# A change to a kernel

A Trainium2 kernel in Tile. Each change is traced through the code before it is run; then its result is given, and at the end why.

## The inputs

From the reference program:

~~~python
D_MODEL = 1024
BATCH = 1
SEQ = 2048
DEPTH = 2
DEC_BATCH = 1
DEC_SEQ = 32
PAST_LEN = 512
CHUNK = 64
HEAD_DIM = 64
ATTN_SCALE = HEAD_DIM ** -0.5
POOL_WINDOWS = (2, 4, 8, 16)
N_POOL_GROUPS = 4
C_POOL = D_MODEL // 2
POOL_GROUP = C_POOL // N_POOL_GROUPS
POOL_PAD = 15
SWA_HEADS = (D_MODEL // 2) // HEAD_DIM
SWA_KV_HEADS = 2
SWA_REP = SWA_HEADS // SWA_KV_HEADS
WINDOW = 128
SWA_NB = WINDOW // CHUNK
MIX_AB = C_POOL + SWA_HEADS * HEAD_DIM
AB_IN = MIX_AB + 2 * SWA_KV_HEADS * HEAD_DIM + MIX_AB
FOX_HEADS = D_MODEL // HEAD_DIM
MIX_C = FOX_HEADS * HEAD_DIM
C_IN = 4 * MIX_C + FOX_HEADS
QBLK = 128
FORGET_BIAS_INIT = 3.0
NORM_EPS = 1e-6
NEG_INF = -1e30
F32 = jnp.float32
kernel_name = 'chunk_causal_pool_swa_fox_hybrid_step'
_drawn_inputs = setup_inputs
def setup_inputs(seed: int = 0) -> dict:
    key = jax.random.key(seed)
    ks = jax.random.split(key, 24)
    nrm = lambda i, shape: jax.random.normal(ks[i], shape, F32)
    return {
        'x_prompt': nrm(0, (BATCH, SEQ, D_MODEL)),
        'x_sample': nrm(1, (DEC_BATCH, DEC_SEQ, D_MODEL)),
        'state_pool': nrm(2, (DEC_BATCH, POOL_PAD, C_POOL)),
        'cache_swa_k': nrm(3, (DEC_BATCH, WINDOW, SWA_KV_HEADS, HEAD_DIM)),
        'cache_swa_v': nrm(4, (DEC_BATCH, WINDOW, SWA_KV_HEADS, HEAD_DIM)),
        'cache_fox_k': nrm(5, (DEC_BATCH, PAST_LEN, FOX_HEADS, HEAD_DIM)),
        'cache_fox_v': nrm(6, (DEC_BATCH, PAST_LEN, FOX_HEADS, HEAD_DIM)),
        'cache_fox_logf': jax.nn.log_sigmoid(FORGET_BIAS_INIT + nrm(7, (DEC_BATCH, PAST_LEN, FOX_HEADS))),
        'norm0_g': 1.0 + 0.02 * nrm(8, (D_MODEL,)),
        'w_in0': nrm(9, (D_MODEL, AB_IN)) * D_MODEL ** -0.5,
        'w_pool': nrm(10, (N_POOL_GROUPS, POOL_GROUP, POOL_GROUP)) * POOL_GROUP ** -0.5,
        'pool_scale': 1.0 + 0.1 * nrm(11, (C_POOL,)),
        'swa_qn_g': 1.0 + 0.02 * nrm(12, (HEAD_DIM,)),
        'swa_kn_g': 1.0 + 0.02 * nrm(13, (HEAD_DIM,)),
        'swa_sinks': 0.5 * nrm(14, (SWA_HEADS,)),
        'w_out0': nrm(15, (MIX_AB, D_MODEL)) * MIX_AB ** -0.5,
        'norm1_g': 1.0 + 0.02 * nrm(16, (D_MODEL,)),
        'w_in1': nrm(17, (D_MODEL, C_IN)) * D_MODEL ** -0.5,
        'b_forget': FORGET_BIAS_INIT + 0.5 * nrm(18, (FOX_HEADS,)),
        'fox_qn_g': 1.0 + 0.02 * nrm(19, (HEAD_DIM,)),
        'fox_kn_g': 1.0 + 0.02 * nrm(20, (HEAD_DIM,)),
        'w_out1': nrm(21, (MIX_C, D_MODEL)) * MIX_C ** -0.5,
    }
def setup_inputs(seed=0):
    import zlib
    import numpy as np
    out = dict(_drawn_inputs(seed))
    spreads = {}
    factors = {'cache_fox_logf': 12.244,
     'norm0_g': 2.927,
     'swa_qn_g': 8.0,
     'swa_kn_g': 2.806,
     'swa_sinks': 64.0,
     'norm1_g': 2.798,
     'fox_qn_g': 8.0,
     'fox_kn_g': 2.944}
    for name, (base, spread) in spreads.items():
        noise = np.random.default_rng([zlib.crc32(name.encode()), seed]).standard_normal(out[name].shape)
        drawn = base * np.exp(spread * noise) if base else spread * noise
        out[name] = __import__('jax').numpy.asarray(drawn.astype(out[name].dtype))
    for name, factor in factors.items():
        out[name] = (out[name] * factor).astype(out[name].dtype)
    return out
~~~

## The kernel

This version passes the check below. Parts that the changes do not touch are left out, as marked.

~~~python
from contextlib import ExitStack
import concourse.bass as bass
import concourse.tile as tile
from concourse import mybir
from concourse.masks import make_identity
from concourse._compat import with_exitstack
F32 = mybir.dt.float32
F32R = mybir.dt.float32r
BF16 = mybir.dt.bfloat16
AF = mybir.ActivationFunctionType
ALU = mybir.AluOpType
AX = mybir.AxisListType
PSUM = bass.MemoryType.PSUM
P = 128
D = 1024
KT = D // P
NTOK = 2048
NS = 32
NALL = NTOK + NS
NT = NTOK // P
# ... lines 21 to 23 left out
HD = 64
PAST = 512
WIN = 128
# ... lines 27 to 31 left out
CW = 256
def f32(ap):
    return ap.bitcast(F32)
@with_exitstack
def hybrid_step_kernel(ctx: ExitStack, tc: tile.TileContext, *args):
    nc = tc.nc
    (x_prompt, x_sample, state_pool, cache_swa_k, cache_swa_v, cache_fox_k, cache_fox_v, cache_fox_logf,
     norm0_g, w_in0, w_pool, pool_scale, swa_qn_g, swa_kn_g, swa_sinks, w_out0,
     norm1_g, w_in1, b_forget, fox_qn_g, fox_kn_g, w_out1,
     yp, ys, pool_p, pool_s, swk_p, swv_p, swk_s, swv_s, fk_p, fv_p, fl_p, fk_s, fv_s, fl_s) = args
    xp = x_prompt.rearrange("o t d -> (o t) d")
    xs = x_sample.rearrange("o t d -> (o t) d")
    ypo = yp.rearrange("o t d -> (o t) d")
    yso = ys.rearrange("o t d -> (o t) d")
    fkp = fk_p.rearrange("o t h d -> (o t) (h d)")
    fvp = fv_p.rearrange("o t h d -> (o t) (h d)")
    fks = fk_s.rearrange("o t h d -> (o t) (h d)")
    fvs = fv_s.rearrange("o t h d -> (o t) (h d)")
    def pool_of(**kw):
# ... lines 51 to 59 stand in the diff
    h1T = dram([D, NALL], "h1T")
    q1 = dram([NS, D], "q1")
    k1 = dram([NS, D], "k1")
    v1 = dram([NS, D], "v1")
    qT = dram([16, 2, HD, NTOK], "qT")
    kT = dram([16, 2, HD, NTOK], "kT")
    vH = dram([NTOK, 16, 2 * HD], "vH")
    sg1T = dram([D, NALL], "sg1T")
    m1T = dram([D, NALL], "m1T")
    cT = dram([256, P], "cT")
    cS = dram([80, P], "cS")
    const = ctx.enter_context(pool_of(name="const", bufs=1))
    small = ctx.enter_context(pool_of(name="small", bufs=4))
# ... lines 73 to 78 left out
    ident = ctile([P, P], "ident")
    make_identity(nc, ident)
    identb = ctile([P, P], "identb", BF16)
    nc.vector.tensor_copy(identb, ident)
    maskb = ctile([P, P], "maskb", BF16)
    with pool_of(name="setup", bufs=1) as setup:
# ... lines 85 to 89 left out
    gqs = load_bcast(swa_qn_g, HD, "gqs")
    gks = load_bcast(swa_kn_g, HD, "gks")
    gqf = load_bcast(fox_qn_g, HD, "gqf")
    gkf = load_bcast(fox_kn_g, HD, "gkf")
    for t in (gqs, gqf):
        nc.vector.tensor_scalar_mul(t, t, -(HD ** -0.5))
# ... lines 96 to 100 left out
    fpre = ctile([P, NT, 16], "fpre")
    fpre_s = ctile([NS, 16], "fpre_s")
    mhs = ctile([P, KT, 2 * NS], "mhs", F32R)
    def rstd_of(ss, np_, n, count):
        v = small.tile([P, n], F32, name="rv", tag=f"rv{n}")[:np_]
        r = small.tile([P, n], F32, name="rr", tag=f"rr{n}")[:np_]
        t = small.tile([P, n], F32, name="rt", tag=f"rt{n}")[:np_]
# ... lines 108 to 114 left out
    def split(hi, lo, src, eng_hi, eng_lo):
        if eng_hi is nc.scalar:
            nc.scalar.copy(hi, src)
        else:
            eng_hi.tensor_copy(hi, src)
        eng_lo.tensor_tensor(out=lo, in0=src, in1=f32(hi), op=ALU.subtract)
    pending = []
    def store(dst, src, eng=None):
        pending.append((dst, src, eng or nc.sync))
    def flush(n=0):
        while len(pending) > n:
            dst, src, eng = pending.pop(0)
            eng.dma_start(dst, src)
    class Proj:
        def __init__(self, es, w, tagp, cw, side):
# ... lines 130 to 135 stand in the diff
            self.hs = self.hp.tile([P, KT, 2 * NS], F32R, name="hs", tag="hs")
        def at(self, which, tok, n):
            for (c0, w), t in zip(PIECES, self.h):
                if c0 <= tok and tok + n <= c0 + w:
                    return t[:, which, :, tok - c0:tok - c0 + n]
        def norm(self, xprompt, xsample, g):
            with pool_of(name="norm", bufs=1) as npool:
                gB = npool.tile([P, D], F32, name="gB", tag="gB")
                nc.sync.dma_start(gB, g.unsqueeze(0).to_broadcast([P, D]))
                for t in range(NT + 1):
                    n = P if t < NT else NS
                    xt = npool.tile([P, D], F32, name="xt", tag="xt", bufs=3)[:n]
                    nc.sync.dma_start(xt, xprompt[t * P:(t + 1) * P, :] if t < NT else xsample)
                    pst = self.pt.tile([P, KT, P], F32, name="hps", tag="hps")
                    ss = small.tile([P, 1], F32, name="ss", tag="ss")[:n]
                    nc.scalar.activation(self.at(1, t * P, n) if n == P else pst[:n], xt.rearrange(
                        "p (k t) -> p k t", k=KT), AF.Square, accum_out=ss)
# ... lines 153 to 160 left out
                    for kt in range(KT):
                        nc.tensor.transpose(ps[:, kt, :], hn[:, kt * P:(kt + 1) * P], ident[:n, :n])
                    hi = self.at(0, t * P, n)
                    lo = self.at(1, t * P, n)
                    nc.scalar.copy(hi, ps)
                    nc.vector.tensor_tensor(out=lo, in0=ps, in1=f32(hi), op=ALU.subtract)
                    if t == NT:
                        nc.scalar.copy(self.hs[:, :, 0:NS], f32(hi))
                        nc.scalar.copy(self.hs[:, :, NS:2 * NS], f32(lo))
        def load(self, srcT):
            with pool_of(name="hload", bufs=3) as lp:
                for c0, n in [(c0, P) for c0 in range(0, NTOK, P)] + [(NTOK, NS)]:
                    st = lp.tile([P, KT, P], F32, name="hst", tag="hst")[:, :, :n]
# ... lines 174 to 176 left out
                    split(hi, lo, st, nc.scalar, nc.vector)
                    if c0 == NTOK:
                        nc.scalar.copy(self.hs[:, :, 0:NS], f32(hi))
                        nc.scalar.copy(self.hs[:, :, NS:2 * NS], f32(lo))
        def weights(self, cols, fast=False):
            width = sum(n for _, n in cols)
            hi = self.wp.tile([P, KT, self.cw], F32R, name="whi", tag="whi")[:, :, :width]
            lo = self.wp.tile([P, KT, self.cw], F32R, name="wlo", tag="wlo")[:, :, :width]
            for k in range(KT):
                st = self.wp.tile([P, self.cw], F32, name="wst", tag="wst", bufs=3)[:, :width]
# ... lines 187 to 190 left out
                if fast:
                    split(hi[:, k], lo[:, k], st, nc.scalar, nc.vector)
                else:
                    split(hi[:, k], lo[:, k], st, nc.gpsimd, nc.gpsimd)
            return hi, lo
        def prefetch(self, plan, fast=False):
            self.plan = [list(c) for c in plan]
            self.ahead = self.weights(self.plan.pop(0), fast)
        def next_weights(self):
            cur = self.ahead
            self.ahead = self.weights(self.plan.pop(0)) if self.plan else None
            return cur
        def token_major(self, cols, evac, evac_s):
            whi, wlo = self.next_weights()
            width = sum(n for _, n in cols)
            per = 2 if 2 * width <= 512 else 1
            for t0 in range(0, NT, per):
                ps = self.pm.tile([P, 512], F32, name="pm", tag="pm")[:, :per * width].rearrange(
                    "p (t c) -> p t c", t=per)
                for j in range(per):
                    hi, lo = (self.at(k, (t0 + j) * P, P) for k in range(2))
                    i = 0
                    for kt in range(KT):
                        for a, b in ((hi, whi), (hi, wlo), (lo, whi)):
                            nc.tensor.matmul(ps[:, j, :], a[:, kt, :], b[:, kt, :], start=(i == 0),
                                             stop=(i == 3 * KT - 1))
                            i += 1
                had = len(pending)
                evac(ps, t0, per)
                flush(len(pending) - had)
            ps = self.pm.tile([P, 512], F32, name="pm", tag="pm")[:2 * NS, :width]
            i = 0
            for kt in range(KT):
# ... lines 224 to 230 stand in the diff
            flush()
        def col_chunk(self, whi, wlo, c, tch):
            c0, n = PIECES[tch]
            hi, lo = (self.at(k, c0, n) for k in range(2))
            ps = self.pm.tile([P, 512], F32, name="pm", tag="pm")[:, :n]
            i = 0
            for kt in range(KT):
                for a, b in ((whi, hi), (whi, lo), (wlo, hi)):
# ... lines 239 to 256 stand in the diff
        pj.pm = es.enter_context(pool_of(name="apm", bufs=4, space=PSUM))
        ev_es = ExitStack()
        pj.ev = ev_es.enter_context(pool_of(name="ae", bufs=2))
        wpl_hi = pj.hp.tile([P, 4, P], F32R, name="wpl_hi", tag="wpl_hi")
        wpl_lo = pj.hp.tile([P, 4, P], F32R, name="wpl_lo", tag="wpl_lo")
        spT = pj.hp.tile([P, 4, PAD], F32, name="spT", tag="spT")
        invc = pj.hp.tile([P, PAD], F32, name="invc", tag="invc")
        pj.prefetch([[(1024, 256)]] + [[(512 + c * CW, CW)] for c in range(2)]
# ... lines 265 to 288 stand in the diff
        for j in range(PAD):
            nc.gpsimd.memset(invc[:, j:j + 1], 1.0 / (j + 1))
        with pool_of(name="plw", bufs=1) as plw:
            wst = plw.tile([P, 4, P], F32, name="wst4", tag="wst4")
            nc.sync.dma_start(wst, w_pool.rearrange("g c d -> c g d"))
            split(wpl_hi, wpl_lo, wst, nc.gpsimd, nc.gpsimd)
            sp = plw.tile([PAD, 512], F32, name="sp", tag="sp")
            nc.sync.dma_start(sp, state_pool.rearrange("o t c -> (o t) c"))
            spp = pj.pt.tile([P, KT, P], F32, name="hps", tag="hps")
            for g in range(4):
                nc.tensor.transpose(spp[:, g, :PAD], sp[:, g * P:(g + 1) * P], ident[:PAD, :PAD])
            nc.vector.tensor_copy(spT, spp[:, 0:4, :PAD])
        nc.sync.dma_start(swk_s.rearrange("o t h d -> (o t) (h d)")[0:WIN - NS, :],
# ... lines 302 to 324 stand in the diff
                    flush()
                    store(sg0T[r0:r0 + P, c0:c0 + n], sg)
        for g, win in enumerate(WINDOWS):
            whi, wlo = pj.next_weights()
            prev = None
            for tch in range(NTC):
                last = tch == NTC - 1
                c0, nall = PIECES[tch]
                psu = pj.col_chunk(whi, wlo, 0, tch)
# ... lines 334 to 337 left out
                else:
                    nc.vector.tensor_copy(ext[:, 0:PAD], prev[:, PIECES[tch - 1][1]:][:, :PAD])
                nc.scalar.copy(ext[:, PAD:PAD + npr], psu[:, :npr])
                psg = pj.col_chunk(whi, wlo, P, tch)
# ... lines 342 to 346 left out
                if last:
                    exs = pe.tile([P, PAD + NS], F32, name="exs", tag="exs", bufs=1)
                    nc.vector.tensor_copy(exs[:, 0:PAD], spT[:, g, :])
                    nc.scalar.copy(exs[:, PAD:], psu[:, npr:])
                    segs.append((exs, NS, npr))
                for e, n, at in segs:
# ... lines 353 to 364 left out
                    if tch == 0:
# ... lines 366 to 370 left out
                    split(dh[:, at:at + n], dl[:, at:at + n], df, nc.vector, nc.vector)
                    if last:
                        tp = pj.pm.tile([P, 512], F32, name="pm", tag="pm")
                        nc.tensor.transpose(tp[:PAD, 0:P], e[:, n:PAD + n], ident)
# ... lines 375 to 378 left out
                psw = pj.pm.tile([P, 512], F32, name="pm", tag="pm")[:, :nall]
# ... lines 380 to 384 left out
                flush()
                store(m0T[g * P:(g + 1) * P, c0:c0 + nall], mx, nc.scalar if g == 3 else nc.sync)
                prev = ext
        flush()
    def load_out_weights(pool, wl, w):
        hi = pool.tile([P, KT, D], F32R, name="wohi", tag="wohi", bufs=1)
        lo = pool.tile([P, KT, D], F32R, name="wolo", tag="wolo", bufs=1)
        for kt in range(KT):
            st = wl.tile([P, D], F32, name="xr", tag="xr")
            nc.sync.dma_start(st, w[kt * P:(kt + 1) * P, :])
            split(hi[:, kt], lo[:, kt], st, nc.scalar, nc.vector)
        return hi, lo
    def out_proj(pp, pool, lhs, whi, wlo, xres, dst, n, eng):
        for half in range(2):
            cs = slice(half * 512, (half + 1) * 512)
            ps = pp.tile([P, 512], F32, name="po", tag="po")
            i = 0
            if n == P:
                hi, lo = lhs
                for kt in range(KT):
                    for a, b in ((hi, whi), (hi, wlo), (lo, whi)):
                        nc.tensor.matmul(ps, a[:, kt, :], b[:, kt, cs], start=(i == 0), stop=(i == 3 * KT - 1))
                        i += 1
            else:
                for kt in range(KT):
                    for b in (whi, wlo):
                        nc.tensor.matmul(ps[:2 * NS], lhs[:, kt, :], b[:, kt, cs], start=(i == 0),
                                         stop=(i == 2 * KT - 1))
                        i += 1
                t = pool.tile([NS, 512], F32, name="pos", tag="pos", bufs=1)
                nc.scalar.copy(t, ps[NS:2 * NS, :])
# ... lines 416 to 418 left out
    with ExitStack() as es:
        wk = es.enter_context(pool_of(name="b1", bufs=2))
        wm = es.enter_context(pool_of(name="b2", bufs=2))
        bp = es.enter_context(pool_of(name="b3", bufs=1))
        wl = es.enter_context(pool_of(name="b4", bufs=2))
        p_t = es.enter_context(pool_of(name="bpt", bufs=2, space=PSUM))
        p_s = es.enter_context(pool_of(name="bps", bufs=2, space=PSUM))
        p_a = es.enter_context(pool_of(name="bpa", bufs=2, space=PSUM))
        p_o = es.enter_context(pool_of(name="bpo", bufs=2, space=PSUM))
        rel = wk.tile([P, 2 * P], F32, name="rel", tag="rel", bufs=1)
        nc.gpsimd.iota(rel, pattern=[[-1, 2 * P]], base=P, channel_multiplier=1,
                       allow_small_or_imprecise_dtypes=True)
        nc.vector.scalar_tensor_tensor(out=rel, in0=rel, scalar=-1.0, in1=rel, op0=ALU.mult, op1=ALU.max)
        bias = wk.tile([P, 8, 2 * P], F32, name="bias", tag="bias", bufs=1)
        for h in range(8):
# ... lines 434 to 440 stand in the diff
        def prep_k(ksrc, vsrc, n, kdst, vdst):
            kf = wk.tile([P, P], F32, name="kf", tag="kf")[:n]
            nc.sync.dma_start(kf, ksrc)
            kh = wk.tile([P, 2, 3 * HD], F32R, name="kh", tag="kh")[:n]
            kf3 = kf.rearrange("p (h d) -> p h d", d=HD)
            split(kh[:, :, 0:HD], kh[:, :, HD:P], kf3, nc.gpsimd, nc.gpsimd)
            nc.gpsimd.tensor_copy(kh[:, :, P:], kf3)
            pt = p_t.tile([P, 4, P], F32, name="pt", tag="pt")[:, :, :n]
            for kv in range(2):
                for a in range(2):
                    nc.tensor.transpose(pt[:, 2 * kv + a, :],
                                        f32(kh[:, kv, a * HD:a * HD + P]), ident[:n, :n])
            nc.scalar.copy(kdst, pt)
            vf = wk.tile([P, 2, HD], F32, name="vf", tag="vf")[:n]
            nc.sync.dma_start(vf, vsrc.rearrange("t (h d) -> t h d", d=HD))
            split(vdst[:, :, 0:HD], vdst[:, :, HD:P], vf, nc.gpsimd, nc.gpsimd)
        class Tile:
            pass
        def stage_load(t):
            o = Tile()
            o.t = t
# ... lines 462 to 490 stand in the diff
            for g in range(2):
                pt = p_t.tile([P, 4, P], F32, name="pt", tag="pt")[:, :, :nq]
                for j in range(4):
                    nc.tensor.transpose(pt[:, j, :], f32(qh[:, 4 * g + j, :]), ident[:nq, :nq])
                nc.scalar.copy(o.qs[:, 4 * g:4 * g + 4, :], pt)
            return o
        def stage_scores(o):
            nq, nk = o.nq, o.nk
            pr = wk.tile([P, 8, 256], F32, name="pr", tag="pr")[:nq, :, :nk]
            mn = small.tile([P, 8], F32, name="mn", tag="mn")[:nq]
            sm = small.tile([P, 8], F32, name="sm", tag="sm")[:nq]
            es_ = small.tile([P, 8], F32, name="es_", tag="es_")[:nq]
            for h2 in range(4):
                ps = p_s.tile([P, 2, 256], F32, name="ps", tag="ps")[:nq, :, :nk]
                for j in range(2):
                    h = 2 * h2 + j
                    kv = h // 4
                    nc.tensor.matmul(ps[:, j, :], o.qs[:, h, :], o.keys[2 * kv], start=True, stop=False)
                    nc.tensor.matmul(ps[:, j, :], o.qs[:, h, :], o.keys[2 * kv + 1], start=False, stop=True)
                    nc.vector.tensor_tensor_reduce(out=pr[:, h, :], in0=ps[:, j, :], in1=o.bt[:nq, h, :], scale=1.0,
                                                   scalar=nsink[:nq, h:h + 1], op0=ALU.add, op1=ALU.min,
                                                   accum_out=mn[:, h:h + 1])
                    nc.scalar.activation(pr[:, h, :], pr[:, h, :], AF.Exp, bias=mn[:, h:h + 1], scale=-1.0,
                                         accum_out=sm[:, h:h + 1])
            nc.vector.tensor_tensor(out=es_, in0=mn, in1=nsink[:nq], op=ALU.subtract)
# ... lines 516 to 521 left out
        def stage_values(o):
            nq, r0 = o.nq, o.r0
            sg = wm.tile([P, 4, P], F32, name="sg", tag="sg")[:, :, :nq]
            nc.sync.dma_start(sg, sg0T[:, r0:r0 + nq].rearrange("(k p) t -> p k t", p=P))
            mp = wm.tile([P, 4, P], F32, name="mp", tag="mp", bufs=1)[:, :, :nq]
            nc.sync.dma_start(mp, m0T[:, r0:r0 + nq].rearrange("(k p) t -> p k t", p=P))
            mh = wl.tile([P, KT, P], F32R, name="mh", tag="mh")
            ml = wl.tile([P, KT, P], F32R, name="ml", tag="ml")
            if nq == P:
# ... lines 531 to 535 left out
            split(hi[:, 0:4], lo[:, 0:4], mp, nc.gpsimd, nc.gpsimd)
            mix = wm.tile([P, 4, P], F32, name="mix", tag="mix")[:, :, :nq]
            for g in range(2):
                pa = p_a.tile([P, 4, P], F32, name="pa", tag="pa")[:, :, :nq]
                off = 0
                for bi, (nb, vv) in enumerate(o.blocks):
                    pt = p_t.tile([P, 4, P], F32, name="pt", tag="pt")[:nb, :, :nq]
                    for j in range(4):
                        nc.tensor.transpose(pt[:, j, :], o.pr[:, 4 * g + j, off:off + nb], ident[:nq, :nq])
                    ph = wm.tile([P, 4, P], F32R, name="ph", tag="ph")[:nb, :, :nq]
                    pl = wm.tile([P, 4, P], F32R, name="pl", tag="pl")[:nb, :, :nq]
                    split(ph, pl, pt, nc.scalar, nc.vector)
                    nc.tensor.matmul(pa, vv[:, g, :], ph, start=(bi == 0), stop=False)
                    nc.tensor.matmul(pa, vv[:, g, :], pl, start=False, stop=(bi == len(o.blocks) - 1))
# ... lines 550 to 552 left out
                nc.scalar.copy(tmp[0:64], pe[64:128, 0])
                nc.scalar.copy(tmp[64:128], pe[0:64, 1])
# ... lines 555 to 563 left out
        def stage_norm(o):
# ... lines 565 to 571 left out
            for g in range(2):
                pt = p_t.tile([P, 4, P], F32, name="pt", tag="pt")[:, :, :n]
# ... lines 574 to 598 left out
    with ExitStack() as es:
        pj = Proj(es, w_in1, "c", CW + 16, "right")
        p_t = es.enter_context(pool_of(name="ept", bufs=1, space=PSUM))
        p_a = es.enter_context(pool_of(name="epa", bufs=1, space=PSUM))
        pj.pm = es.enter_context(pool_of(name="cpm", bufs=4, space=PSUM))
        p_s = es.enter_context(pool_of(name="eps", bufs=1, space=PSUM))
        ev_es = ExitStack()
        pj.ev = ev_es.enter_context(pool_of(name="ce", bufs=2))
# ... lines 607 to 609 left out
        for qc in range(4):
            c0 = qc * CW
            cols = [(2048 + c0, CW)] + ([(4096, 16)] if qc == 3 else [])
            def ev_v(ps, t0, per):
                vt = pj.ev.tile([P, 2, CW], F32, name="vt", tag="vt")[:, :per]
                nc.scalar.copy(vt, ps[:, :, 0:CW])
                store(rows(fvp[:, c0:c0 + CW], t0, per), vt)
                vh = pj.ev.tile([P, 2, 4, 2 * HD], F32R, name="vh", tag="vh")[:, :per]
# ... lines 618 to 621 left out
                if qc == 3:
                    nc.vector.tensor_tensor(out=fpre[:, t0:t0 + per, :], in0=ps[:, :, CW:CW + 16],
                                            in1=bfb.unsqueeze(1).to_broadcast([P, per, 16]), op=ALU.add)
            def ev_v_s(so):
                nc.sync.dma_start(v1[:, c0:c0 + CW], so[:, 0:CW])
                nc.sync.dma_start(fvs[:, c0:c0 + CW], so[:, 0:CW])
                if qc == 3:
                    nc.vector.tensor_tensor(out=fpre_s, in0=so[:, CW:CW + 16], in1=bfb[:NS], op=ALU.add)
            pj.token_major(cols, ev_v, ev_v_s)
        with pool_of(name="lf", bufs=1) as lf:
# ... lines 632 to 652 left out
            lp = log_sigmoid(fpre, [P, NT, 16])
# ... lines 654 to 656 left out
            def running_sums(src_h, nt, dst, tag):
# ... lines 658 to 670 left out
                for j in range(0, n, P):
                    m = min(P, n - j)
                    ptr = p_t.tile([P, 512], F32, name="pt", tag="pt")[:m, :P]
                    nc.tensor.transpose(ptr, fo[:, j:j + m], ident)
# ... lines 675 to 677 left out
            lph = lf.tile([P, 16, NT], F32, name="lph", tag="lph")
            nc.vector.tensor_copy(lph, lp.rearrange("p t h -> p h t"))
            running_sums(lph, NT, cT, "p")
            lc = lf.tile([P, 4, 16], F32, name="lc", tag="lc")
            nc.sync.dma_start(lc, cache_fox_logf.rearrange("o (t p) h -> p (o t) h", p=P))
            lsh = lf.tile([P, 16, 5], F32, name="lsh", tag="lsh")
            nc.vector.memset(lsh, 0.0)
            nc.vector.tensor_copy(lsh[:, :, 0:4], lc.rearrange("p t h -> p h t"))
            nc.vector.tensor_copy(lsh[:NS, :, 4:5], ls.unsqueeze(2))
            running_sums(lsh, 5, cS, "s")
        ev_es.close()
# ... lines 689 to 727 stand in the diff
        eye2 = wk.tile([NS, 2 * NS], BF16, name="eye2", tag="eye2")
        for hh in range(2):
            nc.vector.tensor_copy(eye2[:, hh * NS:(hh + 1) * NS], identb[:NS, :NS])
        def cached(t, old, new, cols):
            nc.sync.dma_start(t[:, 0:4, :], old.rearrange("o (t p) h d -> p (o t) (h d)", p=P)[:, :, cols])
            nc.sync.dma_start(t[:NS, 4, :], new[:, cols])
        def sample_pair(hp):
            hc = slice(hp * P, (hp + 1) * P)
            kp = wk.tile([P, 5, P], F32, name="ckp", tag="ckp")
            cached(kp, cache_fox_k, k1, hc)
            qp = wk.tile([NS, P], F32, name="qps", tag="qps")
            nc.sync.dma_start(qp, q1[:, hc])
            cb = wk.tile([2 * NS, NK], F32, name="cbs", tag="cbs")
            for hh in range(2):
                nc.sync.dma_start(cb[hh * NS:(hh + 1) * NS], cSh[2 * hp + hh:2 * hp + hh + 1, 0:NK].to_broadcast([NS, NK]))
            vp = wk.tile([P, 5, P], F32, name="cvp", tag="cvp")
# ... lines 744 to 747 left out
            pt = p_s.tile([P, 1024], F32, name="pss", tag="pss")
            for j in range(4):
                nc.tensor.transpose(pt[:, j * P:(j + 1) * P], kp[:, j, :], ident)
            nc.tensor.transpose(pt[:, PAST:NK], kp[:NS, 4, :], ident[:NS, :NS])
            nc.tensor.transpose(pt[:, NK:NK + NS], qp, ident[:NS, :NS])
            qhi = wk.tile([P, 2, NS], F32R, name="qhi", tag="qhi")
            qlo = wk.tile([P, 2, NS], F32R, name="qlo", tag="qlo")
            for hh in range(2):
                r = slice(hh * HD, (hh + 1) * HD)
                for t in (qhi, qlo):
                    nc.gpsimd.memset(f32(t[r, 1 - hh]), 0.0)
                split(qhi[r, hh], qlo[r, hh], pt[r, NK:NK + NS], nc.vector, nc.vector)
            khi = wk.tile([P, NK], F32R, name="khi", tag="khi")
            klo = wk.tile([P, NK], F32R, name="klo", tag="klo")
            split(khi, klo, pt[:, 0:NK], nc.scalar, nc.vector)
# ... lines 763 to 771 left out
            pr = wk.tile([2 * NS, 5 * P], F32, name="prs", tag="prs")
# ... lines 773 to 775 left out
            nc.scalar.activation(pr[:, :NK], pr[:, :NK], AF.Exp, bias=mn[:, 0:1], scale=-1.0, accum_out=rs)
            nc.vector.reciprocal(rs, rs)
            vhi = wk.tile([P, 5, P], F32R, name="vhi", tag="vhi")
            vlo = wk.tile([P, 5, P], F32R, name="vlo", tag="vlo")
            split(vhi, vlo, vp, nc.gpsimd, nc.gpsimd)
            yield
            pt = p_t.tile([P, 512], F32, name="pt", tag="pt")[:, :10 * NS].rearrange("p (b q) -> p b q", b=5)
            for b in range(5):
                nc.tensor.transpose(pt[:, b, :], pr[:, b * P:(b + 1) * P], ident[:2 * NS, :2 * NS])
            ph = wk.tile([P, 5, 2 * NS], F32R, name="phs", tag="phs")
            pl = wk.tile([P, 5, 2 * NS], F32R, name="pls", tag="pls")
            split(ph, pl, pt, nc.scalar, nc.vector)
# ... lines 788 to 792 left out
            op = wk.tile([2 * NS, P], F32, name="ops", tag="ops")
            nc.vector.tensor_scalar_mul(op, pa, rs[:, 0:1])
            yield
            pt = p_t.tile([P, 512], F32, name="pt", tag="pt")
            nc.tensor.transpose(pt[:, 0:2 * NS], op, ident[:2 * NS, :2 * NS])
            for hh in range(2):
                r = slice(hh * HD, (hh + 1) * HD)
                nc.vector.tensor_scalar_mul(oT[r, hp, :], pt[r, hh * NS:(hh + 1) * NS], 0.5)
        sgs = []
# ... lines 802 to 812 stand in the diff
                    nc.vector.scalar_tensor_tensor(out=sg, in0=sg, scalar=1.0, in1=ps, op0=ALU.add, op1=ALU.mult)
                    flush()
                    store(sg1T[r0:r0 + P, c0:c0 + n], sg, nc.scalar if gc == 3 else nc.sync)
                    if tch == NTC - 1:
                        t = pe.tile([P, NS], F32, name="sgs", tag="sgs", bufs=8)
                        nc.vector.tensor_copy(t, sg[:, n - NS:])
                        sgs.append(t)
                    if unit % 4 == 0 and unit < 32:
                        flight.append(sample_pair(unit // 4))
                    flight = [g for g in flight if next(g, 0) is None]
                    unit += 1
        flush()
        while flight:
            flight = [g for g in flight if next(g, 0) is None]
        for hp in range(8):
            nc.vector.tensor_tensor(out=sgs[hp], in0=oT[:, hp, :], in1=sgs[hp], op=ALU.mult)
            split(mhs[:, hp, 0:NS], mhs[:, hp, NS:2 * NS], sgs[hp], nc.vector, nc.vector)
    with ExitStack() as es:
        st = es.enter_context(pool_of(name="d1", bufs=1))
        ws = es.enter_context(pool_of(name="d2", bufs=2))
        wk = es.enter_context(pool_of(name="d3", bufs=2))
        p_t = es.enter_context(pool_of(name="dpt", bufs=3, space=PSUM))
        p_a = es.enter_context(pool_of(name="dpa", bufs=1, space=PSUM))
        p_s = es.enter_context(pool_of(name="dps", bufs=2, space=PSUM))
        HALF = NTOK // 2
        def load_head(h, half):
            qs, ka, kb, vhl, cb = [wk.tile([P, HALF], F32 if n == "cb" else F32R, name=n, tag=f"{n}{half}",
                                           bufs=2 - half) for n in ("qs", "ka", "kb", "vhl", "cb")]
            ts = slice(half * HALF, (half + 1) * HALF)
            vhl = vhl.rearrange("p (t c) -> p t c", c=P)
            nc.gpsimd.dma_start(qs, qT[h, :, :, ts].rearrange("w d t -> (w d) t"))
            nc.gpsimd.dma_start(ka, kT[h, :, :, ts].rearrange("w d t -> (w d) t"))
            for w in range(2):
                nc.gpsimd.dma_start(kb[w * HD:(w + 1) * HD, :], kT[h, 1 - w, :, ts])
            nc.sync.dma_start(cb, cTh[h:h + 1, ts].to_broadcast([P, HALF]))
            nc.gpsimd.dma_start(vhl, vH[ts, h, :].rearrange("(t p) c -> p t c", p=P))
            tiles[h, half] = qs, ka, kb, vhl, cb
# ... lines 850 to 852 left out
        def scores(h, qb, sm, prs):
# ... lines 854 to 856 left out
            pr = st.tile([P, NTOK], F32, name="pr", tag="pr", bufs=8)
            prs.append(pr)
            mns = []
            for c0 in range(0, L, SCH):
                n = min(SCH, L - c0)
                _, ka, kb, _, cb = tiles[h, c0 // HALF]
                ps = p_s.tile([P, SCH], F32, name="ps", tag="ps")
                for s0 in range(0, n, 512):
                    m = min(512, n - s0)
                    diag = c0 + s0 + m == L
                    ks = slice(s0, s0 + m)
# ... lines 868 to 875 left out
                mns.append(mn)
# ... lines 877 to 879 left out
        def values(h, I, prs, dst, a, o):
# ... lines 881 to 888 left out
            for b in range(nkb):
                r0 = max(0, b - 4 * I)
                pt = p_t.tile([P, 4, P], F32, name="pt", tag="pt")
# ... lines 892 to 911 left out
        def finish(hp, I, op, rs):
            cs = slice(I * 512, (I + 1) * 512)
            pt = p_t.tile([P, 4, P], F32, name="pt", tag="pt")
# ... lines 915 to 943 left out
        def score_group(h, I):
            hp = h // 2
            if hp not in rsd:
                rsd[hp] = small.tile([P, 2, NT], F32, name="rs", tag="rs", bufs=3)
# ... lines 948 to 969 left out
        for n, (h, I) in enumerate(seq):
            hp, hh = divmod(h, 2)
# ... lines 972 to 977 left out
            if hh == 0:
                opd[hp, I] = ws.tile([P, 512], F32, name="op", tag="op", bufs=6)
# ... lines 980 to 990 left out
            ps = p_s.tile([P, SCH], F32, name="ps", tag="ps")
# ... lines 992 to 1009 left out
        for t0 in range(0, NT, 2):
            mix = st.tile([P, KT, 2 * P], F32, name="pr", tag="pr", bufs=8)
            nc.sync.dma_start(mix, m1T[:, t0 * P:(t0 + 2) * P].rearrange("(k p) t -> p k t", p=P))
            for j in range(2):
                r0 = (t0 + j) * P
# ... lines 1015 to 1025 left out
def kernel(**inputs):
# ... lines 1027 to 1033 left out
    for name in _INS:
        a = _np.ascontiguousarray(inputs[name])
        arrays[f"in_{name}_dram"] = a
        args.append(nc.dram_tensor(f"in_{name}_dram", a.shape, _mybir.dt.from_np(a.dtype), kind="ExternalInput").ap())
    for i, (shape, dtype) in enumerate(_OUTS):
        dt = _mybir.dt.from_np(_np.dtype(dtype))
        args.append(nc.dram_tensor(f"out_{i}_dram", shape, dt, kind="ExternalOutput").ap())
# ... lines 1041 to 1044 left out
~~~

## The check

Each version is built for the chip and then run in the instruction-level simulator with its race detector on. The run must end, and the outputs must be finite and agree with the reference within bounds. A version can fail by a data race, a semaphore race, a deadlock, NaN or inf, wrong values, a read of memory that it has not written, or a refusal by the build. The simulator fills memory that was never written with NaN and refuses most reads of bytes that still belong to an earlier tile. Tile gives a tile its slot at its first write; tiles of one tag take their slots in the order in which the code first writes them, while other ready work may be reordered; a deadlock over slots is found when the kernel is built.

## Change 1, to the kernel above

~~~diff
--- before.py
+++ after.py
@@ -51,9 +51,12 @@
         return tc.tile_pool(reuse_waits="tile", **kw)
     def dram(shape, name):
         return tc.dram_tile(shape, F32, name=name)
-    q0 = dram([NALL, 512], "q0")
-    k0 = dram([NALL, 128], "k0")
-    v0 = dram([NALL, 128], "v0")
+    q0 = dram([NS, 512], "q0")
+    k0 = dram([NS, 128], "k0")
+    v0 = dram([NS, 128], "v0")
+    qT0 = dram([8, 2, HD, NTOK], "qT0")
+    kT0 = dram([2, 2, HD, NTOK], "kT0")
+    vH0 = dram([NTOK, 2, 2 * HD], "vH0")
     m0T = dram([512, NALL], "m0T")
     sg0T = dram([512, NALL], "sg0T")
     x1 = dram([NALL, D], "x1")
@@ -130,6 +133,9 @@
             self.w = w
             self.cw = cw
             self.ev = None
+            self.nh = 8
+            self.hb = 3
+            self.late = []
             self.hp = es.enter_context(pool_of(name=tagp + "h", bufs=1, side=side))
             self.wp = es.enter_context(pool_of(name=tagp + "w", bufs=2))
             self.h = [self.hp.tile([P, 2, KT, n], F32R, name=f"h{i}", tag=f"h{i}") for i, (_, n) in enumerate(PIECES)]
@@ -224,7 +230,7 @@
                 for b in (whi, wlo):
                     nc.tensor.matmul(ps, self.hs[:, kt, :], b[:, kt, :], start=(i == 0), stop=(i == 2 * KT - 1))
                     i += 1
-            so = self.ev.tile([NS, self.cw], F32, name="so", tag="so", bufs=1)[:, :width]
+            so = self.ev.tile([P, self.cw], F32, name="so", tag="so", bufs=1)[:NS, :width]
             nc.scalar.copy(so, ps[NS:2 * NS, :])
             nc.vector.tensor_tensor(out=so, in0=ps[0:NS, :], in1=so, op=ALU.add)
             evac_s(so)
@@ -239,18 +245,33 @@
                     nc.tensor.matmul(ps, a[:, kt, c:c + P], b[:, kt, :], start=(i == 0), stop=(i == 3 * KT - 1))
                     i += 1
             return ps
+        def turns(self, new=None):
+            for f in self.late:
+                f()
+            self.late = [new] if new else []
         def head_norm(self, src, np_, nh, gB, eng):
-            sq = self.ev.tile([P, 8, HD], F32, name="sq", tag="sq", bufs=1)[:np_, :nh]
+            sq = self.ev.tile([P, self.nh, HD], F32, name="sq", tag="sq", bufs=1)[:np_, :nh]
             nc.scalar.activation(sq, src, AF.Square)
             ss = small.tile([P, 8], F32, name="ssh", tag="ssh")[:np_, :nh]
             nc.vector.tensor_reduce(out=ss, in_=sq, axis=AX.X, op=ALU.add)
             r = rstd_of(ss, np_, nh, HD)
-            o = self.ev.tile([P, 8, HD], F32, name="hno", tag="hno", bufs=3)[:np_, :nh]
+            o = self.ev.tile([P, self.nh, HD], F32, name="hno", tag="hno", bufs=self.hb)[:np_, :nh]
             nc.vector.tensor_tensor(out=o, in0=src, in1=r.unsqueeze(2).to_broadcast([np_, nh, HD]), op=ALU.mult)
             eng.tensor_tensor(out=o, in0=o, in1=gB[:np_].unsqueeze(1).to_broadcast([np_, nh, HD]), op=ALU.mult)
             return o
     def rows(ap, t0, per):
         return ap[t0 * P:(t0 + per) * P, :].rearrange("(t p) c -> p t c", p=P)
+    def turn(pt, ev, o, t0, h0, npair, dstT):
+        pt = pt[:, :npair * 2 * P].rearrange("p (h t) -> p h t", h=npair)
+        for hp in range(npair):
+            for t in range(2):
+                nc.tensor.transpose(pt[:, hp, t * P:(t + 1) * P], o[:, t, hp * P:(hp + 1) * P], ident)
+        hl = ev.tile([P, 2, npair, 2 * P], F32R, name="qhl", tag="qhl", bufs=npair)
+        split(hl[:, 0], hl[:, 1], pt, nc.scalar, nc.vector)
+        for hh in range(2):
+            for w in range(2):
+                store(dstT[h0 + hh:h0 + 2 * npair:2, w, :, t0 * P:(t0 + 2) * P].rearrange("h d t -> d h t"),
+                      f32(hl[hh * HD:(hh + 1) * HD, w]))
     with ExitStack() as es:
         pj = Proj(es, w_in0, "a", CW, "left")
         pj.pt = es.enter_context(pool_of(name="apt", bufs=2, space=PSUM))
@@ -265,24 +286,31 @@
                     + [[(1792 + c * CW, CW)] for c in range(2)]
                     + [[(g * P, P), (1280 + g * P, P)] for g in range(4)], fast=True)
         pj.norm(xp, xs, norm0_g)
+        pj.nh = 4
+        def turn0(o, t0, h0, npair, dstT, ev):
+            pt = (pj.pm.tile([P, 512], F32, name="pm", tag="pm") if npair == 1 else
+                  pj.pt.tile([P, KT, P], F32, name="hps", tag="hps").rearrange("p k t -> p (k t)")[:, 0:512])
+            turn(pt, ev, o, t0, h0, npair, dstT)
         def ev_kv_full(ps, t0, per):
-            vt = pj.ev.tile([P, 2, P], F32, name="vt", tag="vt")
-            nc.scalar.copy(vt, ps[:, :, 128:256])
-            store(rows(v0, t0, per), vt)
-            if t0 + per == NT:
-                nc.sync.dma_start(swv_p.rearrange("o t h d -> (o t) (h d)"), vt[:, 1, :])
+            vh = pj.ev.tile([P, 2, 2, P], F32R, name="vh", tag="vh")
+            split(vh[:, :, :, 0:HD], vh[:, :, :, HD:], ps[:, :, 128:256].rearrange("p t (h d) -> p t h d", d=HD),
+                  nc.scalar, nc.vector)
+            store(rows(vH0.rearrange("t h c -> t (h c)"), t0, per), f32(vh).rearrange("p t h c -> p t (h c)"))
             kt_ = pj.ev.tile([P, 2, P], F32, name="kt_", tag="kt_", bufs=1)
             nc.vector.tensor_copy(kt_, ps[:, :, 0:128])
             o = pj.head_norm(kt_.rearrange("p t (h d) -> p (t h) d", d=HD), P, 4, gks, nc.gpsimd)
             oo = o.rearrange("p (t h) d -> p t (h d)", t=2)
-            store(rows(k0, t0, per), oo)
             if t0 + per == NT:
+                vt = pj.ev.tile([P, pj.cw], F32, name="so", tag="so", bufs=1)[:, :P]
+                nc.scalar.copy(vt, ps[:, 1, 128:256])
+                nc.sync.dma_start(swv_p.rearrange("o t h d -> (o t) (h d)"), vt)
                 nc.sync.dma_start(swk_p.rearrange("o t h d -> (o t) (h d)"), oo[:, 1, :])
+            pj.turns(lambda ev=pj.ev: turn0(oo, t0, 0, 1, kT0, ev))
         def ev_kv_s(so):
             o = pj.head_norm(so[:, 0:128].rearrange("p (h d) -> p h d", d=HD), NS, 2, gks, nc.gpsimd)
             oo = o.rearrange("p h d -> p (h d)")
-            nc.sync.dma_start(k0[NTOK:NALL, :], oo)
-            nc.sync.dma_start(v0[NTOK:NALL, :], so[:, 128:256])
+            nc.sync.dma_start(k0, oo)
+            nc.sync.dma_start(v0, so[:, 128:256])
             nc.sync.dma_start(swk_s.rearrange("o t h d -> (o t) (h d)")[WIN - NS:WIN, :], oo)
             nc.sync.dma_start(swv_s.rearrange("o t h d -> (o t) (h d)")[WIN - NS:WIN, :], so[:, 128:256])
         pj.token_major([(1024, 256)], ev_kv_full, ev_kv_s)
@@ -302,23 +330,32 @@
                           cache_swa_k.rearrange("o t h d -> (o t) (h d)")[NS:WIN, :])
         nc.sync.dma_start(swv_s.rearrange("o t h d -> (o t) (h d)")[0:WIN - NS, :],
                           cache_swa_v.rearrange("o t h d -> (o t) (h d)")[NS:WIN, :])
+        pj.ev = ev_es.enter_context(pool_of(name="aq", bufs=2))
+        pj.hb = 2
+        pj.nh = 8
         for qc in range(2):
             c0 = qc * CW
             def ev_q(ps, t0, per, c0=c0):
                 o = pj.head_norm(ps.rearrange("p t (h d) -> p (t h) d", d=HD), P, 8, gqs, nc.gpsimd)
-                store(rows(q0[:, c0:c0 + CW], t0, per), o.rearrange("p (t h) d -> p t (h d)", t=per))
+                oo = o.rearrange("p (t h) d -> p t (h d)", t=per)
+                pj.turns(lambda: turn0(oo, t0, c0 // HD, 2, qT0, pj.ev))
             def ev_q_s(so, c0=c0):
                 o = pj.head_norm(so.rearrange("p (h d) -> p h d", d=HD), NS, 4, gqs, nc.gpsimd)
-                nc.sync.dma_start(q0[NTOK:NALL, c0:c0 + CW], o.rearrange("p h d -> p (h d)"))
+                nc.sync.dma_start(q0[:, c0:c0 + CW], o.rearrange("p h d -> p (h d)"))
             pj.token_major([(512 + c0, CW)], ev_q, ev_q_s)
+        whi, wlo = pj.next_weights()
+        first = pj.col_chunk(whi, wlo, 0, 0)
+        pj.turns()
+        flush()
+        ev_es.close()
         pe = es.enter_context(pool_of(name="ape", bufs=2, side="right"))
-        ev_es.close()
         for gc in range(2):
-            whi, wlo = pj.next_weights()
+            if gc:
+                whi, wlo = pj.next_weights()
             for cc in range(2):
                 r0 = gc * CW + cc * P
                 for tch in range(NTC):
-                    ps = pj.col_chunk(whi, wlo, cc * P, tch)
+                    ps = first if gc + cc + tch == 0 else pj.col_chunk(whi, wlo, cc * P, tch)
                     c0, n = PIECES[tch]
                     sg = pe.tile([P, TCH], F32, name="sg", tag="sg")[:, :n]
                     nc.scalar.activation(sg, ps, AF.Silu)
@@ -434,7 +471,6 @@
             nc.vector.tensor_scalar_mul(bias[:, h, :], rel, 2.0 ** (-(h + 1)))
         nc.vector.memset(bias[0:64, :, 192:256], BIG)
         nc.vector.memset(bias[64:128, :, 0:64], BIG)
-        kk = {}
         v2 = {}
         kabs = wm.tile([P, 4, WIN + NS], F32R, name="kabs", tag="kabs", bufs=1)
         v2s = wm.tile([P, 2, 2, P], F32R, name="v2s", tag="v2s", bufs=1)
@@ -462,29 +498,31 @@
             o.nq = nq = P if t < NT else NS
             o.r0 = r0 = t * P
             if t < NT:
-                for u in (t, t + 1):
-                    if u not in kk and u < NT:
-                        kk[u] = wk.tile([P, 4, 2 * P], F32R, name="kk", tag="kk", bufs=4)
-                v2[t] = wk.tile([P, 2, P], F32R, name="v2", tag="v2", bufs=5)
-                prep_k(k0[r0:r0 + P, :], v0[r0:r0 + P, :], P, kk[t][:, :, P:], v2[t])
-                if t + 1 < NT:
-                    nc.gpsimd.tensor_copy(kk[t + 1][:, :, 0:P], f32(kk[t][:, :, P:]))
                 b0 = 0 if t > 0 else 128
                 o.nk = 256 - b0
-                o.keys = [kk[t][:, i, b0:] for i in range(4)]
+                ts = slice(r0 + b0 - 128, r0 + 128)
+                kk = wk.tile([P, 2, 2, 2 * P], F32R, name="kk", tag="kk", bufs=3)[:, :, :, :o.nk]
+                nc.gpsimd.dma_start(kk[:, 0], kT0[:, :, :, ts].rearrange("h w d t -> (w d) h t"))
+                for w in range(2):
+                    nc.gpsimd.dma_start(kk[w * HD:(w + 1) * HD, 1], kT0[:, 1 - w, :, ts].rearrange("h d t -> d h t"))
+                v2[t] = wk.tile([P, 2, P], F32R, name="v2", tag="v2", bufs=5)
+                nc.gpsimd.dma_start(v2[t], vH0[r0:r0 + P, :, :])
+                o.qs = wk.tile([P, 8, P], F32R, name="qs", tag="qs", bufs=3)
+                nc.gpsimd.dma_start(o.qs, qT0[:, :, :, r0:r0 + P].rearrange("h w d t -> (w d) h t"))
+                o.keys = [kk[:, a, kv, :] for kv in range(2) for a in range(2)]
                 o.blocks = [(P, v2[t - 1])] if t > 0 else []
                 o.blocks.append((P, v2[t]))
                 o.bt = bias[:, :, b0:256]
-            else:
-                prep_k(cache_swa_k.rearrange("o t h d -> (o t) (h d)"), cache_swa_v.rearrange(
-                    "o t h d -> (o t) (h d)"), P, kabs[:, :, 0:P], v2s[:, 0])
-                prep_k(k0[r0:r0 + NS, :], v0[r0:r0 + NS, :], NS, kabs[:, :, P:], v2s[:NS, 1])
-                o.nk = WIN + NS
-                o.keys = [kabs[:, i, :] for i in range(4)]
-                o.blocks = [(P, v2s[:, 0]), (NS, v2s[:NS, 1])]
-                o.bt = bias[:NS, :, 0:WIN + NS]
+                return o
+            prep_k(cache_swa_k.rearrange("o t h d -> (o t) (h d)"), cache_swa_v.rearrange(
+                "o t h d -> (o t) (h d)"), P, kabs[:, :, 0:P], v2s[:, 0])
+            prep_k(k0, v0, NS, kabs[:, :, P:], v2s[:NS, 1])
+            o.nk = WIN + NS
+            o.keys = [kabs[:, i, :] for i in range(4)]
+            o.blocks = [(P, v2s[:, 0]), (NS, v2s[:NS, 1])]
+            o.bt = bias[:NS, :, 0:WIN + NS]
             qf = wk.tile([P, 8, HD], F32, name="qf", tag="qf")[:nq]
-            nc.sync.dma_start(qf, q0[r0:r0 + nq, :].rearrange("t (h d) -> t h d", d=HD))
+            nc.sync.dma_start(qf, q0.rearrange("t (h d) -> t h d", d=HD))
             qh = wk.tile([P, 8, P], F32R, name="qh", tag="qh", bufs=1)[:nq]
             split(qh[:, :, 0:HD], qh[:, :, HD:P], qf, nc.gpsimd, nc.gpsimd)
             o.qs = wk.tile([P, 8, P], F32R, name="qs", tag="qs", bufs=3)[:, :, :nq]
@@ -689,39 +727,30 @@
         pj.ev = ev_es.enter_context(pool_of(name="cq", bufs=2))
         cTh = cT.rearrange("(h t) k -> h (t k)", h=16)
         cSh = cS.rearrange("(h t) k -> h (t k)", h=16)
-        def turn(o, t0, c0, dstT):
-            pt = p_t.tile([P, 512], F32, name="pt", tag="pt").rearrange("p (h t) -> p h t", h=2)
-            for hp in range(2):
-                for t in range(2):
-                    nc.tensor.transpose(pt[:, hp, t * P:(t + 1) * P], o[:, t, hp * P:(hp + 1) * P], ident)
-            hl = pj.ev.tile([P, 2, 2, 2 * P], F32R, name="qhl", tag="qhl")
-            split(hl[:, 0], hl[:, 1], pt, nc.scalar, nc.vector)
-            for hh in range(2):
-                for w in range(2):
-                    store(dstT[c0 // HD + hh:c0 // HD + 4:2, w, :, t0 * P:(t0 + 2) * P].rearrange("h d t -> d h t"),
-                          f32(hl[hh * HD:(hh + 1) * HD, w]))
         for base, gB, dst, dstT, out_p, out_s in ((0, gqf, q1, qT, None, None), (1024, gkf, k1, kT, fkp, fks)):
             for qc in range(4):
                 c0 = qc * CW
-                late = []
+                def turn1(oo, t0, c0=c0, dstT=dstT):
+                    turn(p_t.tile([P, 512], F32, name="pt", tag="pt"), pj.ev, oo, t0, c0 // HD, 2, dstT)
                 def ev_q(ps, t0, per):
                     o = pj.head_norm(ps.rearrange("p t (h d) -> p (t h) d", d=HD), P, 8, gB, nc.gpsimd)
                     oo = o.rearrange("p (t h) d -> p t (h d)", t=per)
                     if out_p is not None:
                         store(rows(out_p[:, c0:c0 + CW], t0, per), oo)
-                    if late:
-                        turn(*late.pop())
-                    late.append((oo, t0, c0, dstT))
+                    pj.turns(lambda f=turn1: f(oo, t0))
                 def ev_q_s(so):
-                    turn(*late.pop())
                     o = pj.head_norm(so.rearrange("p (h d) -> p h d", d=HD), NS, 4, gB, nc.gpsimd)
                     oo = o.rearrange("p h d -> p (h d)")
                     nc.sync.dma_start(dst[:, c0:c0 + CW], oo)
                     if out_s is not None:
                         nc.sync.dma_start(out_s[:, c0:c0 + CW], oo)
                 pj.token_major([(base + c0, CW)], ev_q, ev_q_s)
+        whi, wlo = pj.next_weights()
+        first = pj.col_chunk(whi, wlo, 0, 0)
+        pj.turns()
+        flush()
+        ev_es.close()
         pe = es.enter_context(pool_of(name="cpe", bufs=2, side="right"))
-        ev_es.close()
         NK = PAST + NS
         wk = es.enter_context(pool_of(name="e2", bufs=1))
         oT = wk.tile([P, 8, NS], F32, name="oT", tag="oT")
@@ -802,11 +831,12 @@
         flight = []
         unit = 0
         for gc in range(4):
-            whi, wlo = pj.next_weights()
+            if gc:
+                whi, wlo = pj.next_weights()
             for tch in range(NTC):
                 for cc in range(2):
                     r0 = gc * CW + cc * P
-                    ps = pj.col_chunk(whi, wlo, cc * P, tch)
+                    ps = first if unit == 0 else pj.col_chunk(whi, wlo, cc * P, tch)
                     c0, n = PIECES[tch]
                     sg = pe.tile([P, TCH], F32, name="sg", tag="sg", bufs=3)[:, :n]
                     nc.scalar.activation(sg, ps, AF.Tanh, scale=0.5)
~~~

### Trace

1. The hunks in order.
- q0, k0, v0 shrink to 32 rows; new DRAM tiles qT0 [8,2,64,2048], kT0 [2,2,64,2048], vH0 [2048,2,128].
- Proj gains `nh=8`, `hb=3`, `late=[]`.
- `so` becomes [P, cw] sliced to [:NS].
- `turns` is added, head_norm sizes its tiles by `nh` and `hb`, and `turn` becomes shared with tag qhl, `bufs=npair`.
- First projection: nh=4, `turn0`, an ev_kv_full that writes vh, and a borrowed `so` tile for swv_p.
- A second evac pool "aq" with hb=2, nh=8; `first` is hoisted; ev_es closes before "ape" opens.
- The attention stage loads kk, v2 and qs by gpsimd DMA; kk goes to 3 bufs.
- Second projection: the inner turn goes, turn1 and pj.turns come in, and `first` is hoisted again.

2. Closures. Does a delayed lambda see a later trip's values? `oo` and `t0` are locals of each evac call. The kv lambda binds `ev=pj.ev`, so the last kv turn, run inside the first q trip after pj.ev became "aq", still uses "ae", which is open. In ev_q `c0=c0` is a default. In the second projection `f=turn1` with `c0=c0, dstT=dstT` carries the last q chunk's target into the first k trip. Bound correctly.

3. Is every turn run and every store issued? kv trips t0=0,2,...,14: trip 0 only queues; trip 1 turns t0=0; trip 7 turns t0=12; q trip 0 turns t0=14. The final q turn runs in the bare `pj.turns()`, followed by `flush()`, then `ev_es.close()`. token_major's `flush(len(pending) - had)` pops only the older stores, and its final `flush()` empties the list. The columns of kT0 and qT0 are therefore all written before phase b.

4. Geometry of turn. For kv, oo is [P,2,128], npair=1, pt[:, :256]. Two transposes put head 0 on partitions 0-63 and head 1 on 64-127. Stores go to `dstT[hh:2:2, w, :, ...]`, one head each, from hl[hh*64.., w] of [64,1,256]. For q with h0=4, hh=1: 5:8:2 gives heads 5 and 7, matching pairs 0 and 1. Shapes agree on both sides.

5. PSUM. hps is 4096 B, two banks, bufs 2; pm is one bank, bufs 4: eight banks, as before. The 512 columns turn0 takes lie in one bank. In the split the vector instruction has one PSUM input and one SBUF input (`f32(hi)`); the Trainium skill allows at most one from PSUM. It also waits on hi from ScalarE, so the two reads of that bank are ordered.

6. Slots of hno in "aq", hb=2. Within a chunk, o(t+1) takes o(t-1)'s slot, whose transposes were traced in trip t. At the chunk boundary the writes are o6→A, o7→B, sample→A, then o0'. The turn of o7 is traced after o0' is written, because head_norm precedes `pj.turns`. Can this close a cycle? o7's transposes need o7 (finished) and an hps slot, freed by the split of an earlier turn. That split needs a qhl slot of two; the third-last qhl's stores are already flushed. None of these waits on o0'. The matmuls ahead can occupy at most four pm slots, and the turn uses hps, not pm. Ready work may pass a blocked write, so o0' at most waits. Late at worst, but acyclic.

7. qhl in "ae" has one slot. The turn in trip t writes qhl after the stores of trip t-1's turn were queued but before they are flushed. The new write thus needs DMAs traced just after it. Those DMAs depend only on the earlier hl, on sync, and write kT0, which nothing reads yet. While it waits, the turn holds one pm slot; matmul tiles have the other three. The stores need no pm slot. Again there is no cycle, only a traced order that differs from the issue order.

8. The remaining tags. For hno in "ae", three slots, o7 survives the sample tile and its turn comes in the next pool. For "cq" with three: o7, sample, o0', then the turn of o7 before o1'. Borrowed `so`: vt is written in trip 7, read by the swv_p DMA, then token_major's `so` waits for that DMA. Both have shape [P, cw].

9. Space. Old "ae": vt 2048, kt_ 1024, sq 2048, hno 6144, so 1024 = 12288 B. New "ae": vh 4096, kt_ 1024, sq 1024, hno 3072, so 1024, qhl 2048 = 12288 B. "aq": sq 2048, hno 4096, so 1024, qhl 8192 = 15360 B. The norm pool, closed by then, held at least gB 4096 + xt 12288 = 16384 B beside "ae" in the passing code, so "aq" fits in what it vacated. "ape" and "cpe" now open after their evac pools close, which only lowers the peak. kk drops from 16 to 12 KiB.

10. Does the score algebra survive? The old keys were [hi;lo] and [lo;hi] per kv head. The new `kk[:, 0]` is "(w d) h t", hi on 0-63 and lo on 64-127; the w-loop fills `kk[:, 1]` from `1 - w`. The list runs kv outer, a inner, matching `o.keys[2 * kv]`. qs is [hi;lo] per head. t=0: ts=0:128, nk=128. t=1: 0:256. t=15: 1792:2048. vH0 holds hi in 0:64 and lo in 64:128, as `vv[:, g, :]` expects.

11. DMA rules. The F32 to F32R loads cast; the Trainium skill ties a cast to GpSimd's queue, and all these loads use `nc.gpsimd.dma_start`. The partition is dim 0 on every SBUF side. qs makes about 128×8 = 1024 runs, the same count as the existing vhl load. DRAM store-to-load order is on dram tiles that Tile tracks.

12. Liveness in phase b. kk has 3 bufs; its reads are in stage_scores beside `o.qs`, which already had 3. The pipeline driver is left out, but kk no longer outlives qs. v2 keeps 5. The sample branch reads k0, v0, q0 with 32 rows, all written by ev_kv_s and ev_q_s. `return o` cuts no code needed by a prompt tile.

13. Hoisted `first`: next_weights is still called once per gate chunk, since `if gc` skips only chunk 0. `first` stands for gc=cc=tch=0, and for unit 0 in the second projection, both column 0 of piece 0. One pm slot is held across turns that use hps or p_t.

14. Weighing. No step found wrong data, an unwritten read or an illegal operand. The riskiest accesses are the slot waits of steps 6 and 7; in step 7 the reader that frees the slot is traced after the next writer. They close because `pj.turns` and `flush` work depends only on finished tiles and on slots that the work of earlier turns and trips frees. A residual risk is the builder's treatment of those inverted orders. The forecast is a pass.

Verdict before the run: it passes the check (chance of passing: 75 in 100).

### Result

The version passed the check.

## Why change 1 passed

A near version produced NaN or inf:

~~~text
NonfiniteError: qT_70 has 32768 nan elements, 25%
~~~

From that version to this one:

~~~diff
--- before.py
+++ after.py
@@ -738,5 +738,5 @@
                     if out_p is not None:
                         store(rows(out_p[:, c0:c0 + CW], t0, per), oo)
-                    pj.turns(lambda: turn1(oo, t0))
+                    pj.turns(lambda f=turn1: f(oo, t0))
                 def ev_q_s(so):
                     o = pj.head_norm(so.rearrange("p (h d) -> p h d", d=HD), NS, 4, gB, nc.gpsimd)
~~~

It could most easily have broken where a turn runs one trip late. `pj.turns` runs the turn kept from the trip before, so the last turn of a chunk (t0=14) runs inside the next chunk's first trip, after `def turn1(oo, t0, c0=c0, dstT=dstT)` has bound the name anew. `lambda f=turn1: f(oo, t0)` fixes the function when the lambda is made. `turn1` in turn fixes `c0` and `dstT` by its defaults.

The near version's `lambda: turn1(oo, t0)` looks the name up when called. The t0=14 block of the first q chunk then goes to heads 4 to 7, and nothing writes qT heads 0 to 3 at tokens 1792 to 2047. Later blocks shift likewise, the last q block into `kT`; the final k block goes home, because the bare `pj.turns()` runs before any rebinding.

The message fits. The load `qT[h, :, :, ts]` over `HALF` reads 2 × 64 × 1024 = 131072 elements, of which 2 × 64 × 256 = 32768, or 25%, were never written. That load with half 1 and a head from 0 to 3 is the likely one, since the message names only `qT_70`. The deciding rule, late lookup of a closure's name, comes from the code; the NaN fill is the checker's.

On a chip. No chip run of this version is shown, and a pass in the simulator leaves that open.

The trace in hindsight. Step 2 decided it: `f=turn1` "carries the last q chunk's target into the first k trip", the very line the near version lacks. Step 3 supplies the late trip: a chunk's t0=14 turn runs in the next chunk's first trip. The recounts hold: 12288 B for old and new "ae", 15360 B for "aq", eight PSUM banks, 1024 runs for qs. Step 14 ranked the slot waits of steps 6 and 7 above the binding; the pass settles its doubt about the builder's handling of those inverted orders. Step 12 did not need the left-out pipeline driver, since kk no longer outlives qs.

To carry over. When work is deferred as a lambda past the end of the loop trip that made it, check every free name for rebinding before the call, and trace the last trip of one chunk into the first trip of the next.
